# A change to a kernel

A Trainium2 kernel in Tile. Each change is traced through the code before it is run; then its result is given, and at the end why.

## The inputs

From the reference program:

~~~python
D_MODEL = 2048
BATCH = 1
SEQ = 128
DEPTH = 1
DEC_BATCH = 1
DEC_SEQ = 512
PAST_LEN = 128
GRID_W = 64
NORM_EPS = 1e-6
N_MOD = 6
GDN_HEADS = 8
GDN_DK = 128
GDN_DV = 128
GDN_CONV = 3
GDN_CHUNK = 64
MLA_HEADS = 8
MLA_Q_LORA = 512
MLA_KV_LORA = 512
MLA_NOPE = 128
MLA_ROPE = 64
MLA_DV = 128
MLA_QK = MLA_NOPE + MLA_ROPE
ROPE_THETA = 10000.0
Q_BLOCK = 128
D_FF = 5632
FFN_CONV = 3
GDN_QKV_W = GDN_HEADS * (2 * GDN_DK + GDN_DV)
GDN_OUT_W = GDN_HEADS * GDN_DV
MLA_OUT_W = MLA_HEADS * MLA_DV
MIX_W = GDN_OUT_W + MLA_OUT_W
IN_SPLITS = (GDN_QKV_W, GDN_OUT_W, 2 * GDN_HEADS, 2 * GDN_HEADS, MLA_Q_LORA, MLA_KV_LORA, MLA_ROPE)
IN_COLS = GDN_QKV_W + GDN_OUT_W + 4 * GDN_HEADS + MLA_Q_LORA + MLA_KV_LORA + MLA_ROPE
kernel_name = 'hybrid_gdn_mla_prefix_dit_step'
~~~

The reference program's inputs, by name, type and shape:

~~~text
x_prompt: float32 [1, 128, 2048]
x_sample: float32 [1, 512, 2048]
state_gdn: float32 [1, 1, 2, 8, 128, 128]
cache_mla_ckv: float32 [1, 1, 128, 512]
cache_mla_kpe: float32 [1, 1, 128, 64]
c: float32 [1, 2048]
c_ctx: float32 [2048]
w_ada: float32 [1, 2048, 12288]
b_ada: float32 [1, 12288]
norm1_g: float32 [1, 2048]
w_in: float32 [1, 2048, 5216]
gdn_conv_w: float32 [1, 3, 3072]
gdn_a_log: float32 [1, 2, 8]
gdn_dt_bias: float32 [1, 2, 8]
gdn_norm_g: float32 [1, 128]
mla_q_norm_g: float32 [1, 512]
mla_w_q_b: float32 [1, 512, 1536]
mla_kv_norm_g: float32 [1, 512]
mla_w_kv_b: float32 [1, 512, 2048]
w_out: float32 [1, 2048, 2048]
norm2_g: float32 [1, 2048]
w_up: float32 [1, 2048, 11264]
ffn_conv_w: float32 [1, 3, 11264]
ffn_conv_b: float32 [1, 11264]
w_down: float32 [1, 5632, 2048]
final_norm_g: float32 [2048]
~~~

## The kernel

This version passes the check below. Parts that the changes do not touch are left out, as marked.

~~~python
from contextlib import ExitStack
import concourse.bass as bass
import concourse.tile as tile
from concourse import bass_utils, mybir
from concourse._compat import with_exitstack
F32 = mybir.dt.float32
F32R = mybir.dt.float32r
AF = mybir.ActivationFunctionType
ALU = mybir.AluOpType
AX = mybir.AxisListType
PSUM = bass.MemoryType.PSUM
DRAM = bass.MemoryType.DRAM
P = 128
# ... lines 14 to 19 left out
NF = 44
C0 = 192
CH = 320
PW = 641
# ... lines 24 to 58 left out
def step_kernel(ctx: ExitStack, tc: tile.TileContext, a, dbg=None, stop=None):
# ... lines 60 to 86 left out
    g_d = dram.tile([NF, P, T], F32, name="g_d")
# ... lines 88 to 99 left out
    raws_, parts = {}, {}
# ... lines 101 to 107 left out
    def split_chunk(raw, n, pl, bufs, on_pool=False):
# ... lines 109 to 111 left out
        (pool if on_pool else dve).tensor_tensor(lo[:, :, 0:n], raw[:, :, 0:n], hi.bitcast(F32)[:, :, 0:n], ALU.subtract)
        return hi, lo
    def w_split(i):
        if i < len(plan) and i not in parts:
            w_load(i)
            parts[i] = split_chunk(*raws_[i], wp, 2, i in pooled)
    def w_next():
# ... lines 119 to 125 left out
        return parts.pop(i)
    bg = []
    def spawn(gen):
        bg.append([gen, 0])
    fill = {"step": 3.0, "due": 0.0, "gen": None}
    def fill_tick(n=1.0):
        if fill["gen"]:
            fill["due"] += n / fill["step"]
            while fill["due"] >= 1.0:
                fill["due"] -= 1.0
                next(fill["gen"], None)
    def tick():
        fill_tick()
        for e in list(bg):
# ... lines 140 to 142 left out
            try:
                e[1] = (next(e[0]) or 1) - 1
# ... lines 145 to 174 left out
    def tok_chunks(ps, ext=0):
        return [(ps[:, C0:TL], slice(0, CH)), (ps[:, TL:C0 + T + ext], slice(CH, T + ext))]
    def dense(movs, sink, ntile=2, before=None, alloc=None, ext=0):
        ps = [(alloc or ps_pair)(i) for i in range(ntile)]
# ... lines 179 to 193 left out
        act.activation(out, ps, AF.Ln, scale=inv, bias=epst)
        act.activation(out, out, AF.Exp, scale=-0.5)
    def col_sums(acc):
        ps = ps_pair(0)
# ... lines 198 to 208 left out
        ps = bank("ada_ps")
# ... lines 210 to 229 left out
    def modulated(x, rb, hi, lo, kt, scale, v):
# ... lines 231 to 234 left out
        (pool if kt % 2 else dve).tensor_tensor(lo[:, kt, 0:T], v, hi.bitcast(F32)[:, kt, 0:T], ALU.subtract)
    def gemv_fill(pl, jobs):
# ... lines 237 to 243 left out
        def finish(g, acc):
            ps = fill["ps"]()
# ... lines 246 to 297 left out
    fill["ps"] = lambda: bank("ada_ps")
    with tc.tile_pool(name="xp", bufs=1, side="right") as xp:
        cond = xp.tile([P, KT, 4], F32R, name="cond")
        dve.tensor_copy(cond[:, :, 0:2], csil)
        dve.tensor_tensor(cond[:, :, 2:4], csil, cond.bitcast(F32)[:, :, 0:2], ALU.subtract)
# ... lines 303 to 315 left out
        def part(j):
# ... lines 317 to 326 left out
        ps = [ps_pair(0), ps_pair(1), ps3.tile([P, 1024], F32, name="mm2")]
        for kg in range(4):
            for j in range(LA) if kg == 0 else ():
                part(j)
            for j in (2 * kg, 2 * kg + 1):
                part(j + LA)
# ... lines 333 to 344 left out
        fill["step"] = SH
        fill["gen"] = gemv_fill([xp, 2, 1], ada_jobs(2 * NSP, 16))
# ... lines 347 to 361 left out
        for _ in fill["gen"]:
            pass
        dve.tensor_copy(h_hi[:, :, T:T + 2], mod[:, 0:KT, :])
        dve.tensor_tensor(h_lo[:, :, T:T + 2], mod[:, 0:KT, :], h_hi.bitcast(F32)[:, :, T:T + 2], ALU.subtract)
# ... lines 366 to 372 left out
    fill["step"] = 3.5
    fpl = [fst.enter_context(tc.tile_pool(name="fpool", bufs=1, side="right")), 2, 1]
    fill["gen"] = gemv_fill(fpl,
                            [z_job(0, 4, a["w_z0"]), z_job(4, EZ, a["w_z1"])] + ada_jobs(32, 80))
    gz = hst.enter_context(tc.tile_pool(name="gz", bufs=1))
    gp = gst.enter_context(tc.tile_pool(name="gp", bufs=1, side="right"))
# ... lines 379 to 394 left out
    def biased(func, lat, ctx_, ps, rows=slice(0, P)):
# ... lines 396 to 413 left out
    def gates(ps):
# ... lines 415 to 435 left out
        dve.scalar_tensor_tensor(g, u, -1.0, e, ALU.add, ALU.subtract)
# ... lines 437 to 447 left out
        dve.tensor_tensor(gl_, g, gh.bitcast(F32), ALU.subtract)
# ... lines 449 to 457 left out
        dve.tensor_tensor(edec, pcv[:, 2], gc, ALU.subtract)
        act.activation(edec, edec, AF.Exp)
        act.activation(egl, pcv[:, 2], AF.Exp)
    def gdn(h, st):
# ... lines 462 to 618 left out
        def scaled(bs, pv, upd):
            vs = gp.tile([P, 2, P], F32, name="vs") if upd else None
            for d in range(2):
                if upd:
                    dve.tensor_scalar(vs[:, d, :], pv[:, d * P:(d + 1) * P], cc[:, 2, d, bs[d]:bs[d] + 1], None,
# ... lines 624 to 626 left out
            return vs
        def s_upd(bs, vs):
            pn = bank("s_ps")
            for d in range(2):
                pe.matmul(pn[:, d * P:(d + 1) * P], ktok[:, bs[d], :], vs[:, d, :], start=True, stop=True)
# ... lines 632 to 648 left out
        vs = scaled((4, 4), pvc, True)
        for s in range(4):
# ... lines 651 to 658 left out
            if s == 0:
                pn = s_upd((4, 4), vs)
# ... lines 661 to 671 left out
            vs = scaled(bs, pv, s < 3)
# ... lines 673 to 678 left out
            if s < 3:
                pn = s_upd(bs, vs)
# ... lines 681 to 717 left out
    def gdn_q(h, st):
# ... lines 719 to 724 left out
        pq = bank("q_ps")
        for b in range(5):
            pe.matmul(pq[:, b:b + 1], q2[:, blk(b)], ones[:, 0:1], start=True, stop=True)
        dve.tensor_scalar(st["sm"][:, 4, :], pq[:, 0:5], EPS, 128.0 * EPS, ALU.add, ALU.mult)
# ... lines 729 to 787 left out
    while not heads[H - 1].get("normed"):
# ... lines 789 to 804 left out
    def split(dst_hi, dst_lo, src):
        act.copy(dst_hi, src)
        dve.tensor_tensor(dst_lo, src, dst_hi.bitcast(F32), ALU.subtract)
# ... lines 808 to 837 left out
    fill["ps"] = lambda: bank2("ada_ps")
    fill["step"] = 1.0
# ... lines 840 to 856 left out
    def key_rope():
# ... lines 858 to 864 left out
        dve.tensor_tensor(krs[64:128, :], kr, krs.bitcast(F32)[0:64, :], ALU.subtract)
# ... lines 866 to 869 left out
    def p_rope(w, quad, i):
        ps = proj_ps()
# ... lines 872 to 878 left out
        for e in range(2):
# ... lines 880 to 884 left out
            dve.tensor_tensor(ql, rr[s, :], st_.bitcast(F32)[s, :], ALU.subtract)
            hd[4 * quad + 2 * i + e]["r"] = (st_, ql)
    def p_q(w, h, i):
        ps = proj_ps()
# ... lines 889 to 895 left out
        ps = proj_ps()
# ... lines 897 to 904 left out
        ps = proj_ps()
# ... lines 906 to 1015 left out
    for n, (h, x) in enumerate(steps):
# ... lines 1017 to 1023 left out
        if npiece:
            next(pieces, None)
# ... lines 1026 to 1028 left out
        fill_tick(ft)
        t_part(n, 2)
        if npiece:
            next(pieces, None)
        fill_tick(ft)
        a_part(n)
    mst.close()
    if stop == "mla":
        sp.dma_start(dbg("d_mix", (16, P, T)), mix_d)
        return
    nst = ctx.enter_context(ExitStack())
    nrm = nst.enter_context(tc.tile_pool(name="nrm", bufs=1))
    acc = nrm.tile([P, T], F32, name="acc2")
    def residual(x, ps, t, gate):
        for cc, sl in ((0, slice(0, TL)), (1, slice(TL, T))):
            dve.scalar_tensor_tensor(x[:, sl], ps[:, C0 + sl.start:C0 + sl.stop],
                                     mod[:, gate + t, cc:cc + 1], x[:, sl], ALU.mult, ALU.add)
    def sumsq(acc, sq, x, t):
        if t == 0:
            act.activation(acc, x, AF.Square)
        else:
            act.activation(sq, x, AF.Square)
            dve.tensor_tensor(acc, acc, sq, ALU.add)
    with tc.tile_pool(name="op", bufs=1) as op:
        m_hi = op.tile([P, KT, T], F32R, name="m_hi")
        m_lo = op.tile([P, KT, T], F32R, name="m_lo")
        ms, xt = {}, {}
        def m_load(k):
            if k < KT:
                ms[k] = op.tile([P, T], F32, tag="m", name="m", bufs=4)
                sp.dma_start(ms[k], mix_d[k])
        def x_load(t):
            if t < KT:
                xt[t] = op.tile([P, T], F32, tag="xt", name="xt", bufs=6)
                sp.dma_start(xt[t], a["x"][:, t, :])
        def m_split(kg):
            for k in range(4 * kg, 4 * kg + 4):
                if k == 0:
                    for k2 in range(4):
                        m_load(k2)
                split(m_hi[:, k, :], m_lo[:, k, :], ms.pop(k))
                m_load(k + 4)
            x_load(kg)
        fill["step"] = FW
        fpl[:] = [op, FB, 2]
        nps = [0]
        def three(i):
            nps[0] += 1
            return psa.tile([P, 1024], F32, tag="pj", name="pj", bufs=1) if nps[0] % 3 == 0 else ps_pair(nps[0] % 3 - 1)
        for p in range(8):
            def o_sink(i, ps):
                t = 2 * p + i
                x = xt.pop(t)
                residual(x, ps, t, 32)
                sp.dma_start(x2_d[t], x)
                sumsq(acc, op.tile([P, T], F32, tag="sq", name="sq3", bufs=2), x, t)
                x_load(t + 4)
            dense(lambda kt: (m_hi[:, kt, :], m_lo[:, kt, :]), o_sink, before=m_split if p == 0 else None, alloc=three)
        for _ in fill["gen"]:
            pass
    fill["gen"] = None
    sums = col_sums(acc)
    nst.close()
    fst.close()
    pst.close()
    psf = ctx.enter_context(tc.tile_pool(name="psf", bufs=2, space=PSUM))
    ust = ctx.enter_context(ExitStack())
    bp = ctx.enter_context(tc.tile_pool(name="bp", bufs=1))
    bt = [[bp.tile([P, 7, CH], F32R, name=f"b_{q}{j}") for q in ("hi", "lo")] for j in range(8)]
    P1, P2, P3, P4, P5, P6, P7 = 0, 1, 2, 3, 4, 5, 6
    def bset(i, j):
        return bt[j][0][:, i, :], bt[j][1][:, i, :]
    def sub(out, x, y):
        pool.tensor_tensor(out, x, y, ALU.subtract)
    wy = ctx.enter_context(tc.tile_pool(name="wy", bufs=1, side="right"))
    raw, us, vs = {}, {}, {}
    def u_load(t, pl=None):
        if t < 2 * NF:
            r1 = wp.tile([P, 4, 256], F32, tag="wraw", name="wraw")
            r2 = pl or wx.tile([P, 4, 256], F32, tag="wraw2", name="wraw2", bufs=2)
# ... lines 1109 to 1128 stand in the diff
        if p == NF:
            return None
        t = 2 * p + g // 3
        src = vs.pop(p) if g == 6 else (raw[t][1], raw[t][0], us.get(t))[g % 3]
# ... lines 1133 to 1142 stand in the diff
        rstd_bcast(rb, sums, 1.0 / D)
        xt = {}
        def x2_load(n):
            if n < KT:
                kt = (0, 8, 4, 12)[n // 4] + n % 4
                xt[kt] = hp2.tile([P, T], F32, tag="xt", name="x2t", bufs=XB)
                sp.dma_start(xt[kt], x2_d[kt])
        def modulated2(kt):
            x = xt[kt]
            (pool if kt % 2 else dve).tensor_tensor(x, x, rb, ALU.mult)
            for cc, sl in ((0, slice(0, TL)), (1, slice(TL, T))):
                act.activation(x[:, sl], x[:, sl], AF.Identity, scale=mod[:, 64 + kt, cc:cc + 1],
                               bias=mod[:, 48 + kt, cc:cc + 1])
            return x
        def b_sums(j):
            b1, b2 = xt.pop(j), xt.pop(8 + j)
            b11, b12, b21, b22 = b1[:, 0:CH], b1[:, CH:T], b2[:, 0:CH], b2[:, CH:T]
            t1 = hp2.tile([P, CH], F32, name="t1", bufs=2)
            sub(t1, b12, b11)
            t2 = hp2.tile([P, CH], F32, name="t2", bufs=2)
            sub(t2, b22, t1)
            sub(b12, b22, b12)
            sub(b21, t2, b21)
            for n, src in ((P5, t1), (P6, t2), (P7, b12), (P4, b21)):
                split(*bset(n, j), src)
        ps = [ps_pair(i) if i < 2 else psf.tile([P, 1024], F32, tag="dn", name="dn") for i in range(4)]
        for n in range(XB - 4):
            x2_load(n)
        for c in range(4):
            j0 = 4 * (c // 2)
            first, second = (P1, P7) if c % 2 == 0 else (P2, P3)
            for j in range(j0, j0 + 4):
                x = modulated2(j + 8 * (c % 2))
                split(*bset(first, j), x[:, 0:CH])
                split(*bset(second, j), x[:, CH:T])
                if c == 0:
                    x2_load(XB - 4 + j)
            for p in range(2):
                hi, lo = w_next()
                for k in range(4):
                    mh, ml = zip(bset(first, j0 + k), bset(second, j0 + k))
                    for q, (wt, m) in enumerate(((hi, mh), (hi, ml), (lo, mh))):
                        for i in range(2):
                            for (o, _), x in zip(tok_chunks(ps[2 * p + i]), m):
                                pe.matmul(o, wt[:, k, i * P:(i + 1) * P], x, start=c + k + q == 0,
                                          stop=c == 3 and k == 3 and q == 2)
            if c % 2:
                for j in range(j0, j0 + 4):
                    if j == JA:
                        u_load(4, wp.tile([P, 4, 256], F32, tag="wraw", name="wraw"))
                        w = u_prep(2, 0)
                        u_sums(4)
                    if j == JB:
                        w_g1 = u_prep(2, 1)
                    b_sums(j)
                    x2_load(XB + 2 * j)
                    x2_load(XB + 1 + 2 * j)
    cp = ctx.enter_context(tc.tile_pool(name="cp", bufs=1, side="right"))
    wst = ctx.enter_context(ExitStack())
    wx = wst.enter_context(tc.tile_pool(name="wx", bufs=1, side="right"))
    raws = []
    for name in ("rawa", "rawg"):
        r = cp.tile([P, 643], F32, name=name)
        for z in (0, 513, 642):
            pool.memset(r[:, z:z + 1], 0.0)
        raws.append(r)
    def fconv(i, j):
        dst = cp.tile([P, PW], F32, name="ca" if i == 0 else "cg")
        act.activation(dst, raws[i][:, 1:642], AF.Identity, scale=v1(V_FW + 88 + j), bias=v1(V_FB + j))
        dve.scalar_tensor_tensor(dst, raws[i][:, 0:641], v1(V_FW + j), dst, ALU.mult, ALU.add)
        dve.scalar_tensor_tensor(dst, raws[i][:, 2:643], v1(V_FW + 176 + j), dst, ALU.mult, ALU.add)
        return dst
    aa = {}
    def g_out(p):
        c, g = aa.pop(p)
        dve.tensor_tensor(g, g, c, ALU.mult)
        sp.dma_start(g_d[p, :, 0:TL], g[:, 0:TL])
        sp.dma_start(g_d[p, :, TL:T], g[:, TL + 1:T + 1])
    def plain_post(p):
        for i in range(2):
            act.copy(raws[i][:, 1:513], ps[2 * p + i][:, C0:C0 + TL])
            act.copy(raws[i][:, 514:642], ps[2 * p + i][:, C0 + TL:C0 + T])
        c, g = fconv(0, p), fconv(1, NF + p)
# ... lines 1226 to 1228 left out
    pq, tt = {}, {}
    def u_mm(p, g, w):
        if g < 3:
            pq[p, g] = ps_pair(g) if g < 2 else psf.tile([P, 1024], F32, tag="dn", name="dn")
        if g == 6:
            pq[p, 6] = psf.tile([P, 1024], F32, tag="dn", name="dn")
        jobs = []
        for u, n in enumerate((P6, P6) if g == 6 else ((P2, P4), (P1, P7), (P5, P3))[g % 3]):
            o = pq[p, 6][:, 0:CH] if g == 6 else pq[p, g % 3][:, 512 * u:512 * u + CH]
# ... lines 1238 to 1245 left out
    def u_post(p, g):
        if p < 2:
            return
        q24, q17, q53, q6 = (pq.get((p, n)) for n in (0, 1, 2, 6))
        half = (slice(0, CH), slice(512, 512 + CH))
        if g == 4:
            x = cp.tile([P, CH], F32, name="x")
            y = cp.tile([P, CH], F32, name="y")
            tt[p] = (x, y)
            act.copy(x, q17[:, half[0]])
            act.copy(y, q17[:, half[1]])
            dve.tensor_tensor(raws[0][:, 1:CH + 1], x, q24[:, half[0]], ALU.add)
            dve.tensor_tensor(raws[1][:, 1:CH + 1], y, q24[:, half[1]], ALU.subtract)
        if g == 6:
            x, y = tt.pop(p)
            z = cp.tile([P, CH], F32, name="z")
            dve.tensor_tensor(x, x, q6[:, half[0]], ALU.add)
            dve.tensor_tensor(z, x, q53[:, half[0]], ALU.add)
            pool.tensor_tensor(y, x, y, ALU.add)
            pool.tensor_tensor(raws[1][:, 1:CH + 1], raws[1][:, 1:CH + 1], x, ALU.add)
            for d, c in cols(raws[0]):
                dve.tensor_tensor(d, z[:, c], q53[:, 512 + c.start:512 + c.stop], ALU.add)
            tt[p] = y
        if g == 7:
            y = tt.pop(p)
            for d, c in cols(raws[1]):
                dve.tensor_tensor(d, y[:, c], q53[:, c], ALU.add)
            aa[p] = fconv(0, p)
            act.activation(aa[p], aa[p], AF.Silu)
        if g == 8:
            aa[p] = (aa[p], fconv(1, NF + p))
        if g == 9:
            g_out(p)
            for n in (0, 1, 2, 6):
                pq.pop((p, n))
# ... lines 1281 to 1286 left out
    def x_pieces(t, tok=slice(0, T)):
        parts = [(xw[t], slice(0, T))] if t in xw else [(xh[t][0], slice(0, CH)), (xh[t][1], slice(CH, T))]
        out = []
        for x, sl in parts:
# ... lines 1291 to 1303 left out
    def g_prep(j, tmp=None, eng=None):
# ... lines 1305 to 1308 left out
        for o, x, y in ((t1, b12, b11), (b12, b22, b12), (t2, b22, t1), (t4, t2, b21)):
            (eng or pool).tensor_tensor(o, x, y, ALU.subtract)
# ... lines 1311 to 1321 left out
    def d_sums(i):
        if i < len(order) and order[i][0] > 0:
            r = draw[i]
            ws[i] = s = wy.tile([P, 4, 256], F32, name=("us", "vs")[i % 2])[:, 0:3]
# ... lines 1326 to 1345 left out
    def plain(p, w):
        ps = [ps_pair(i) if p % 2 else psf.tile([P, 1024], F32, tag="dn", name="dn") for i in range(2)]
# ... lines 1348 to 1350 left out
        for n, (part, m) in enumerate(((0, 0), (0, 1), (1, 0))):
            for i in range(2):
                for k in range(4):
                    for (o, _), x in zip(tok_chunks(ps[i]), mov(k, m)):
                        pe.matmul(o, w[part][:, ((1, 3), (0, 2))[k // 2][i], k % 2 * P:k % 2 * P + P], x,
# ... lines 1356 to 1371 left out
        else:
            js = ((2, Q6), (0, Q5), (1, Q3))
        jobs = [(q, lambda h, k, m=m: h[:, m, k * P:k * P + P]) for m, q in js]
        for q, wt in jobs:
            for k in range(2):
                for m in range(2):
                    pe.matmul(dq[q], wt(w[0], k), bs[(2 * n + k) % 6][m][:, q, :], start=n == grp[0] and k + m == 0, stop=False)
        for q, wt in jobs:
            for k in range(2):
                pe.matmul(dq[q], wt(w[1], k), bs[(2 * n + k) % 6][0][:, q, :], start=False, stop=n == grp[-1] and k == 1)
        return dict(dq)
    def add(eng, out, x, y, op=ALU.add):
        eng.tensor_tensor(out, x, y, op)
    dt = {}
    def d_post(u, q):
        i, c = units[u]
        b, p, n = order[i]
        if n != blocks[b][1][-1]:
            return
        if c == "W":
            for t, ps in zip((2 * p, 2 * p + 1), q):
                for x, sl in x_pieces(t):
                    act.copy(x, ps[:, C0 + sl.start:C0 + sl.stop])
            return
        new = b == 1
        c11, c12, c21, c22 = (xh[2 * p + m // 2][m % 2] for m in range(4))
        if c == "R":
            x = cp.tile([P, CH], F32, name="x")
            y = cp.tile([P, CH], F32, name="y")
            dt[p] = (x, y)
            act.copy(x, q[Q1])
            act.copy(y, q[Q7])
            if new:
                add(dve, c11, x, q[Q2])
                dve.scalar_tensor_tensor(c21, y, -1.0, q[Q4], ALU.mult, ALU.subtract)
            else:
                add(dve, c11, c11, q[Q2])
                add(dve, c11, c11, q[Q1])
                add(dve, c21, c21, q[Q4], ALU.subtract)
            return
        x, y = dt.pop(p)
        add(dve, x, x, q[Q6], ALU.subtract)
        if new:
            add(dve, c12, x, q[Q5], ALU.subtract)
            add(pool, y, x, y)
            add(dve, c12, c12, q[Q3])
            add(pool, c21, c21, x, ALU.subtract)
            add(dve, c22, q[Q5], y, ALU.subtract)
        else:
            add(dve, y, y, x)
            add(dve, c12, c12, q[Q5], ALU.subtract)
            add(dve, c12, c12, q[Q3])
            add(dve, c22, c22, q[Q5])
            add(pool, c12, c12, x)
            add(pool, c21, c21, y, ALU.subtract)
            add(pool, c22, c22, y, ALU.subtract)
        if n == 10:
            finish.append(p)
    finish, sq, xres = [], {}, {}
    def residual2(p, half):
        if p == 0:
            sq["acc"] = cp.tile([P, PW], F32, name="ca")[:, 0:T]
        tok = (slice(0, CH), slice(CH, T))[half] if half is not None else slice(0, T)
        for t, xr in zip((2 * p, 2 * p + 1), xres[p]):
            for x, sl, cc in x_parts(t, tok):
                dve.scalar_tensor_tensor(x, x, mod[:, 80 + t, cc:cc + 1], xr[:, sl], ALU.mult, ALU.add)
            if p < 7:
                s2 = sq["acc"] if t == 0 else cp.tile([P, PW], F32, name="cg")[:, 0:T]
            else:
                s2 = sq[t]
            for x, sl in x_pieces(t, tok):
                act.activation(s2[:, sl], x, AF.Square)
            if 0 < t < 14:
                pool.tensor_tensor(sq["acc"], sq["acc"], s2, ALU.add)
    def r_load(p):
        if p < 8:
            xres[p] = [pools["dx"].tile([P, T], F32, tag="graw", name="graw", bufs=4) for _ in range(2)]
            for i in range(2):
                sp.dma_start(xres[p][i], x2_d[2 * p + i])
    plain_post(0)
# ... lines 1452 to 1457 stand in the diff
                u_load(2 * p + g // 3 + 2)
# ... lines 1459 to 1472 stand in the diff
        if n == 5:
            d_load(0)
        if n < 6:
            w2 = u_prep(p, seq[n + 1])
        else:
            d_load(1)
            w2 = d_prep(0)
        if n == 5:
            wst.close()
# ... lines 1482 to 1487 stand in the diff
    xw.update({t: xf[t // 3][:, t % 3 * T:t % 3 * T + T] for t in range(12)})
    xh.update({t: (x[:, 0:CH], x[:, CH:T]) for t, x in xw.items()})
    xh.update({12 + i: (xf[2 * i][:, 3 * T:7 * CH], xf[2 * i + 1][:, 3 * T:7 * CH]) for i in range(2)})
    for t in (14, 15):
        xw[t] = pools["dx"].tile([P, T], F32, name=f"xw{t}")
        xh[t] = (xw[t][:, 0:CH], xw[t][:, CH:T])
    def g_first(j):
        g_load(j)
        b1, b2 = graw[j]
        yield
        tmp = bp.tile([P, 7 * CH], F32, tag=f"b_hi{2 + j}", name=f"t_hi{2 + j}")
        t12, t4 = tmp[:, 0:T], tmp[:, T:T + CH]
        hi, lo = bs[j]
        split(hi[:, Q1, :], lo[:, Q1, :], b1[:, 0:CH])
        split(*(t[:, Q7, :] for t in bs[4 + j]), b1[:, CH:T])
        split(*(t[:, Q2:Q3 + 1, :].rearrange("p n c -> p (n c)") for t in bs[j]), b2)
        yield
        g = g_prep(j, (t12, t4), dve)
        next(g)
        yield
        for n in ((Q7,), (Q4,), (Q5, Q6)):
            src = {Q7: b1[:, CH:T], Q4: t4, Q5: t12}[n[0]]
            split(*(t[:, n[0]:n[-1] + 1, :].rearrange("p n c -> p (n c)") for t in bs[j]), src)
            yield
        bs[2 + j][0] = bp.tile([P, 7, CH], F32R, tag=f"b_hi{2 + j}", name=f"b_hi{2 + j}")
    early = [g_first(j) for j in range(2)]
    for g in early * 2:
        next(g)
    for g in (4, 6, 7, 8, 9):
        u_post(p, g)
    def g_steps():
        for g in early:
            next(g)
            yield True
        for g in early:
            for _ in g:
                yield True
        for m in range(2, 4):
            g_load(m)
        yield True
        for c in range(1, 11):
            gens = [g_prep(2 * c), g_prep(2 * c + 1)]
            for g in gens:
                next(g)
                yield True
            while c == 10 and block[0] < 9:
                yield False
            for g in gens:
                for _ in g:
                    yield True
            if c < 10:
                for m in range(2):
                    g_load(2 * c + 2 + m)
            for _ in range(3 if c == 9 else 0):
                yield True
            while c < 9 and block[0] < c:
                yield False
    block = [0]
    prep = g_steps()
    for u in range(len(units)):
        b, p, n = order[units[u][0]]
        block[0] = b
        w2 = d_prep(u + 1)
        q = d_mm(u, w)
        w = w2
        if u:
            d_post(u - 1, q0)
        q0 = q
        if finish and units[u][1] == "S":
            done = finish.pop(0)
            residual2(done, None)
            r_load(done + 2)
        for _ in range({0: 5, 9: 2}.get(b, 1)):
            next(prep, None)
        if b == 9 and p == 0 and units[u] == (units[u][0], "R") and n == 10:
            for _ in prep:
                pass
            r_load(0)
            r_load(1)
    d_post(len(units) - 1, q0)
# ... lines 1568 to 1580 left out
def _layout(i):
# ... lines 1582 to 1633 left out
    w = i["w_up"][0].reshape(4, 4, P, 2, NF, P)
    out["w_up"] = w.transpose(4, 0, 2, 1, 3, 5).reshape(NF, 4, P, 4, 256)
# ... lines 1636 to 1660 left out
~~~

## The check

Each version is built for the chip and then run in the instruction-level simulator with its race detector on. The run must end, and the outputs must be finite and agree with the reference within bounds. A version can fail by a data race, a semaphore race, a deadlock, NaN or inf, wrong values, a read of memory that it has not written, or a refusal by the build. The simulator fills memory that was never written with NaN and refuses most reads of bytes that still belong to an earlier tile. Tile gives a tile its slot at its first write; tiles of one tag take their slots in the order in which the code first writes them, while other ready work may be reordered; a deadlock over slots is found when the kernel is built.

## Change 1, to the kernel above

~~~diff
--- before.py
+++ after.py
@@ -1109,20 +1109,23 @@
             sp.dma_start(r1, a["w_up"][t // 2, t % 2])
             sp.dma_start(r2, a["w_up"][t // 2, 2 + t % 2])
             raw[t] = (r1, r2)
-    def u_sums(t):
-        if t >= 2 * NF:
+    def u_sums(t, parts=(0, 1)):
+        if not 4 <= t < 2 * NF:
             return
         r1, r2 = raw[t]
         a11, a21, a12, a22 = r1[:, :, 0:P], r1[:, :, P:256], r2[:, :, 0:P], r2[:, :, P:256]
-        us[t] = wy.tile([P, 4, 256], F32, name="us")
-        if t % 2 == 0:
-            vs[t // 2] = wy.tile([P, 4, 256], F32, name="vs")
+        if 0 in parts:
+            us[t] = wy.tile([P, 4, 256], F32, name="us")
         s1, s4 = us[t][:, :, 0:P], us[t][:, :, P:256]
-        s2 = vs[t // 2][:, :, (t % 2) * P:(t % 2) * P + P]
-        pool.tensor_tensor(s1, a21, a22, ALU.add)
-        sub(a21, a11, a21)
-        sub(s2, s1, a11)
-        sub(s4, a12, s2)
+        if 0 in parts:
+            dve.tensor_tensor(s1, a21, a22, ALU.add)
+            dve.tensor_tensor(a21, a11, a21, ALU.subtract)
+        if 1 in parts:
+            if t % 2 == 0:
+                vs[t // 2] = wy.tile([P, 4, 256], F32, name="vs")
+            s2 = vs[t // 2][:, :, (t % 2) * P:(t % 2) * P + P]
+            dve.tensor_tensor(s2, s1, a11, ALU.subtract)
+            dve.tensor_tensor(s4, a12, s2, ALU.subtract)
     def u_prep(p, g):
         if g == 7:
             p, g = p + 1, 0
@@ -1133,10 +1136,6 @@
         hi = wp.tile([P, 4, 256], F32R, tag="whi", name="whi")
         lo = wp.tile([P, 4, 256], F32R, tag="wlo", name="wlo")
         split(hi, lo, src)
-        if g == 2:
-            u_sums(t + 1)
-        if g == 6:
-            u_sums(2 * p + 2)
         return hi, lo
     with tc.tile_pool(name="hp2", bufs=1, side="right") as hp2:
         rb = hp2.tile([P, T], F32, name="rb3")
@@ -1452,6 +1451,7 @@
     plain_post(1)
     fill["gen"] = gemv_fill([wst.enter_context(tc.tile_pool(name="fp2", bufs=1, side="right")), 2, 1], ada_jobs(80, 96))
     u_load(5)
+    U_POSTS = {0: (6,), 1: (7,), 2: (), 3: (), 4: (8,), 5: (4,), 6: ()}
     for p in range(2, NF - 1):
         for g in range(7):
             if g in (2, 5):
@@ -1459,14 +1459,15 @@
             w2 = u_prep(p, g + 1) if (p, g) != (2, 0) else w_g1
             u_mm(p, g, w)
             w = w2
+            if g in (2, 3) and p > 2:
+                fill["ps"] = lambda: pq[p - 1, 6][:, 512:1024]
+                next(fill["gen"], None)
+            for n in U_POSTS[g]:
+                u_post(p if n == 4 else p - 1, n)
+            for t, part in {2: ((2 * p + 1, 0),), 3: ((2 * p + 1, 1),), 5: ((2 * p + 2, 0),), 6: ((2 * p + 2, 1),)}.get(g, ()):
+                u_sums(t, (part,))
             if g == 6:
-                fill["ps"] = lambda: pq[p, 6][:, 512:1024]
-            if g == 6 or g == 4 and p > 2:
-                next(fill["gen"], None)
-            if g < 4:
-                u_post(p - 1, g + 6)
-            if g == 5:
-                u_post(p, 4)
+                u_post(p - 1, 9)
     p = NF - 1
     seq = (0, 1, 2, 6, 3, 4, 5)
     for n, g in enumerate(seq):
@@ -1482,6 +1483,8 @@
             pools["dx"] = ctx.enter_context(tc.tile_pool(name="dx", bufs=1, side="right"))
         u_mm(p, g, w)
         w = w2
+        if n == 1:
+            u_sums(2 * p + 1)
         if n < 4:
             u_post(p - 1, n + 6)
     xf = [bp.tile([P, 7 * CH], F32, tag=f"b_{q}{j}", name=f"x_{q}{j}") for j in (6, 7) for q in ("hi", "lo")]
~~~

### Trace

1. Hunks in order.
   - Hunk 1: `u_sums(t, parts=(0, 1))` is split. Part 0 writes `us[t]` (tag "us", pool `wy`, bufs=1) and raw `a21`. Part 1 writes `vs[t//2]` (tag "vs") and `s4`. All four operations move from `pool` to `dve`, and the guard becomes `4 <= t < 2*NF`.
   - Hunk 2: `u_prep` loses its two `u_sums` calls.
   - Hunk 3: `U_POSTS` is added.
   - Hunk 4: in the main loop the fill moves to g = 2, 3 and uses `pq[p - 1, 6]`. Posts 8 and 9 move to g = 4 and 6. The split sums go to g = 2, 3, 5, 6.
   - Hunk 5: the tail gets `u_sums(2 * p + 1)` at n == 1.

2. What does `u_prep` need? Its source is `(raw[t][1], raw[t][0], us.get(t))[g % 3]`, or `vs.pop(p)` at g == 6.
   - g 0 and 3 read r2, which the sums never write.
   - g 1 and 4 read r1 after `a21` is rewritten, so they need part 0.
   - g 2 and 5 need `us` with both halves (parts 0 and 1).
   - g 6 needs both halves of `vs[p]`.

3. First trips, p=2. Before the loop, `u_prep(2, 0)`, `u_sums(4)` with both parts and `u_prep(2, 1)` run. This gives us[4], the first half of vs[2], and the rewritten a21 of raw[4].
   - (2,0) takes `w_g1`.
   - (2,1) preps g=2 from us[4], complete.
   - (2,2) loads t=6, preps g=3 from raw[5][1], then runs sums (5,0). us[5] takes the "us" slot, whose old reader was the split at (2,1).
   - (2,3) preps g=4 from raw[5][0], with a21 rewritten at (2,2), then runs (5,1). t is odd, so it fills the second half of vs[2] and us[5].s4.
   - (2,4) preps g=5 from us[5], complete.
   - (2,5) loads t=7, preps g=6 by `vs.pop(2)` with both halves written, then runs (6,0). us[6] follows the read of us[5].
   - (2,6) preps (3,0) from raw[6][1], then runs (6,1). vs[3] is first written after vs[2] was read.
   - (3,0) preps g=1 from raw[6][0], rewritten at (2,5). (3,1) preps us[6].

   No prep comes before its producer in trace order, so Tile's tracking carries each read-after-write.

4. Can a `u_load` take a raw slot that still has a later reader, now that sums are later? In steady state there are two slots of "wraw2".
   - `u_load(2p+2)` at (p,2) displaces raw[2p]. Its last accesses are the prep at (p-1,6), the prep of g=1 at (p,0) and part 1 at (p-1,6), all earlier.
   - `u_load(2p+3)` at (p,5) displaces raw[2p+1]. Its last accesses are the g=4 prep and part 1, both at (p,3).
   - At the start raw[4] holds two "wraw" tiles, but every reader of raw[4] is traced before `u_load(5)`. The count of `wp` buffers is not printed. Even with two, r1 of raw[5] and r1 of raw[6] displace finished tiles.

   There is no slot cycle here.

5. Middle and last trips. At p=20 sums run for t=41, 41, 42, 42, the same pattern. At p=42 they run for 85 and 86; `u_load(87)` runs at (42,5), and vs[43] begins at (42,6).
   - Tail p=43, seq (0,1,2,6,3,4,5): n=0 preps g=1 from raw[86], n=1 preps g=2 from us[86], and then `u_sums(87)` runs both parts.
   - n=2 preps g=6, `vs.pop(43)`, with both halves present. n=3 preps g=3, n=4 preps g=4 after the rewrite, n=5 preps g=5 from us[87].
   - `wst.close()` at n == 5 comes after the last use of raw[87][1].

   The old call for t=88 returned at once, so nothing is lost by dropping it.

6. Operand legality of the moved sums: VectorE, fp32, SBUF tiles all starting at partition 0, so there is no quadrant mismatch. The in-place `a21 = a11 - a21` writes exactly the addresses it reads. The Trainium skill's page on VectorE says that `tensor_tensor` has no 2-port mode, so split-half streaming does not arise. The same values come out in the same order of arithmetic. VectorE reading its own `s1` is a same-engine dependency, and the semaphores there are generated by Tile. `parts` is now a parameter that shadows the dict; inside `u_sums` nothing needs the dict.

7. Posts: does a delayed 8 or 9 meet an overwritten buffer?
   - Post (p-1,8) at g=4 reads `raws[1]`. The next writer is u_post(p,4) at g=5. A one-trip gap, but the order holds.
   - Post (p-1,9) at g=6 reads ca and cg. The next "ca" is written at (p+1,1), the next "cg" at (p+1,4).
   - `aa[p-1]` is a tile after 7, a tuple after 8, and is popped at 9.
   - For p=2, `if p < 2: return` covers posts of index 1, while `u_post(2, 4)` gets p=2.
   - In the tail, 6 to 9 of p=42 run at n = 0..3, with pq[42, ...] unpopped.

8. PSUM "dn", two buffers. A slot is free for pq[p,2], first written at (p,2), at the latest once pq[p-1,2] is done, last read by post 7 at (p,1). A slot is free for pq[p,6], written at (p,6), at the latest once pq[p-1,6] is done, now touched by fills at (p,2) and (p,3). Both are traced earlier. The fill half `[:, 512:1024]` is its own 2 KiB bank. u_mm for g == 6 writes only `[:, 0:CH]` in the other bank, so `first_mm` clearing cannot reach across.

9. Fill lambda: p is bound late. At g 2 and 3, key (p-1,6) exists because the pop moved to g=6, and p > 2 makes (2,6) the first. The old lambda at g == 4 would have looked up a pq[p,6] not yet made, so the old `finish` calls fell on g == 6 trips. The new lookup is valid at every call.

10. Does the fill still complete? Old `next` calls: 41 at g == 6 plus 40 at g == 4, giving 81. New: 2·40 = 80. No drain follows the loop, and `mod[:, 80 + t]` is needed by `residual2`. The yields of `gemv_fill` and the bodies of `ada_jobs` and `finish` are left out. Only a generator whose last `finish` falls exactly on call 81 would lose data. Likewise, if one `finish` kept its PSUM tile across a yield from (p,3) to (p+1,2), it would block pq[p,6]. It is called as a plain function in the printed signature, and nothing printed shows either. This stays a residual risk.

11. New loop names `n`, `t` and `part` are local to `step_kernel`. Printed closures that use t take it as a parameter or bind it themselves. `part` was a function used in the first projection, finished long before.

12. Weighing: sums, posts and PSUM slots all close in order. The riskiest new access is the fill's write into `pq[p - 1, 6][:, 512:1024]`. It is closed by post 9, and with it the pop, moving to `if g == 6: u_post(p - 1, 9)`. What remains open is the one missing `next` call. The forecast is a pass.

Verdict before the run: it passes the check (chance of passing: 88 in 100).

### Result

The version passed the check. It also gave the right result on a Trainium2 chip.

## Why change 1 passed

A near version read memory that it had not written, or went out of bounds:

~~~text
RuntimeError: Attempt to read data for sbuf tensor us_16142 (id: 1651) accessed memory that's potentially conflicting with
  - us_15949 (line 1118, id: 1627)
~~~

From that version to this one:

~~~diff
--- before.py
+++ after.py
@@ -1452,5 +1452,5 @@
     fill["gen"] = gemv_fill([wst.enter_context(tc.tile_pool(name="fp2", bufs=1, side="right")), 2, 1], ada_jobs(80, 96))
     u_load(5)
-    U_POSTS = {0: (6,), 1: (7,), 2: (), 3: (8,), 4: (), 5: (4,), 6: ()}
+    U_POSTS = {0: (6,), 1: (7,), 2: (), 3: (), 4: (8,), 5: (4,), 6: ()}
     for p in range(2, NF - 1):
         for g in range(7):
@@ -1460,13 +1460,12 @@
             u_mm(p, g, w)
             w = w2
-            if g == 6:
-                fill["ps"] = lambda: pq[p, 6][:, 512:1024]
-            if g == 6 or g == 2 and p > 2:
+            if g in (2, 3) and p > 2:
+                fill["ps"] = lambda: pq[p - 1, 6][:, 512:1024]
                 next(fill["gen"], None)
             for n in U_POSTS[g]:
                 u_post(p if n == 4 else p - 1, n)
-            for t, part in {2: ((2 * p + 1, 0),), 4: ((2 * p + 1, 1),), 5: ((2 * p + 2, 0),), 6: ((2 * p + 2, 1),)}.get(g, ()):
+            for t, part in {2: ((2 * p + 1, 0),), 3: ((2 * p + 1, 1),), 5: ((2 * p + 2, 0),), 6: ((2 * p + 2, 1),)}.get(g, ()):
                 u_sums(t, (part,))
-            if g == 4:
+            if g == 6:
                 u_post(p - 1, 9)
     p = NF - 1
~~~

The tightest read of a `us` tile is the `u_prep(p, 5)` that runs during trip g = 4. Its source is `us.get(t)` with t = 2p + 1, and `split` reads the whole tile. In each trip `w2 = u_prep(p, g + 1)` comes before the `u_sums` calls, so both halves must be written by the end of trip 3. Part 0 writes `s1` at g = 2, and the entry `3: ((2 * p + 1, 1),)` writes `s4` at g = 3.

The near version had `4: ((2 * p + 1, 1),)`. There trip 4 split `us[2p+1]` first and wrote `s4` afterwards. The "us" tag has one slot, so the unwritten half still held the previous `us` tile. The message fits this: the read of `us_16142` conflicts with `us_15949`, an earlier `us` tile. That the bytes are the `s4` half is likely, since the message gives no byte range.

That most reads of bytes of an earlier tile are refused comes from the checker's description, and the message shows one; Tile's dependencies follow the order in which the code is written. The other sums are also in time: `us[2p+2]` is finished at g = 6 and split at (p+1, 1), and the second half of `vs[p]` is written at g = 3 and split in trip 5.

The trace in hindsight. The forecast was right. Step 3 decided it: (2,3) completes `us[5]` before (2,4) splits it.

Step 9 is false in "exists because the pop moved to g=6". The fill precedes the posts in a trip, so a pop at g = 3 would also have come after both fills. Step 12's "closed by post 9, and with it the pop, moving" repeats this. It also ranks that PSUM write as riskiest, when the `us` half was the tighter edge.

The counts 81 and 80 in step 10 recount correctly. Its doubt about `gemv_fill` rested on left-out lines; the pass settles that the schedule builds and that 80 calls leave the outputs within bounds. Step 9's placement of the old `finish` calls was an inference.

To carry over. When a producer is split into parts across trips of a loop that prepares one trip ahead, check that the last part is written before the trip in which the look-ahead call reads the whole tile, counting the order inside the trip.
